# A change to a kernel

A Trainium2 kernel in raw Bass for eight cores. Each change is traced through the code before it is run; then its result is given, and at the end why.

## The inputs

From the reference program:

~~~python
D_MODEL = 1024
BATCH = 8
SEQ = 4096
DEPTH = 2
N_MIXERS = 2
D_FF = 2816
NORM_EPS = 1e-6
GLA_HEADS = 4
GLA_DK = D_MODEL // 2
GLA_DV = D_MODEL
GLA_HEAD_K = GLA_DK // GLA_HEADS
GLA_HEAD_V = GLA_DV // GLA_HEADS
GLA_GATE_RANK = 16
GLA_TAU = 16.0
GLA_CHUNK = 64
GLA_IN = 2 * GLA_DK + 2 * GLA_DV + GLA_GATE_RANK
DIFF_HEADS = 8
DIFF_HEAD_DIM = D_MODEL // (2 * DIFF_HEADS)
DIFF_V_DIM = 2 * DIFF_HEAD_DIM
DIFF_IN = 3 * D_MODEL
Q_BLOCK = 128
kernel_name = "hybrid_gla_diffattn_macaron"
def setup_inputs(seed: int = 0) -> dict:
    key = jax.random.key(seed)
    ks = iter(jax.random.split(key, 64))
    def w(shape, fan_in):
        return jax.random.normal(next(ks), shape, jnp.float32) * (fan_in ** -0.5)
    def gain(n):
        return 1.0 + 0.02 * jax.random.normal(next(ks), (n,), jnp.float32)
    def small(shape, s):
        return s * jax.random.normal(next(ks), shape, jnp.float32)
    inp = {"x": jax.random.normal(next(ks), (BATCH, SEQ, D_MODEL), jnp.float32)}
    inp["l0_norm_ffn1"] = gain(D_MODEL)
    inp["l0_ffn1_w_in"] = w((D_MODEL, 2 * D_FF), D_MODEL)
    inp["l0_ffn1_w_down"] = w((D_FF, D_MODEL), D_FF)
    inp["l0_norm_mix"] = gain(D_MODEL)
    inp["l0_gla_w_in"] = w((D_MODEL, GLA_IN), D_MODEL)
    inp["l0_gla_w_gate2"] = w((GLA_GATE_RANK, GLA_DK), GLA_GATE_RANK)
    inp["l0_gla_b_gate2"] = small((GLA_DK,), 0.1)
    inp["l0_gla_norm_out"] = gain(GLA_HEAD_V)
    inp["l0_gla_w_out"] = w((GLA_DV, D_MODEL), GLA_DV)
    inp["l0_norm_ffn2"] = gain(D_MODEL)
    inp["l0_ffn2_w_in"] = w((D_MODEL, 2 * D_FF), D_MODEL)
    inp["l0_ffn2_w_down"] = w((D_FF, D_MODEL), D_FF)
    inp["l1_norm_ffn1"] = gain(D_MODEL)
    inp["l1_ffn1_w_in"] = w((D_MODEL, 2 * D_FF), D_MODEL)
    inp["l1_ffn1_w_down"] = w((D_FF, D_MODEL), D_FF)
    inp["l1_norm_mix"] = gain(D_MODEL)
    inp["l1_diff_w_in"] = w((D_MODEL, DIFF_IN), D_MODEL)
    inp["l1_diff_lambda_q1"] = small((DIFF_HEAD_DIM,), 0.1)
    inp["l1_diff_lambda_k1"] = small((DIFF_HEAD_DIM,), 0.1)
    inp["l1_diff_lambda_q2"] = small((DIFF_HEAD_DIM,), 0.1)
    inp["l1_diff_lambda_k2"] = small((DIFF_HEAD_DIM,), 0.1)
    inp["l1_diff_norm_out"] = gain(DIFF_V_DIM)
    inp["l1_diff_w_out"] = w((D_MODEL, D_MODEL), D_MODEL)
    inp["l1_norm_ffn2"] = gain(D_MODEL)
    inp["l1_ffn2_w_in"] = w((D_MODEL, 2 * D_FF), D_MODEL)
    inp["l1_ffn2_w_down"] = w((D_FF, D_MODEL), D_FF)
    inp["final_norm"] = gain(D_MODEL)
    return inp
~~~

## The kernel

This version passes the check below. Parts that the changes do not touch are left out, as marked.

~~~python
import numpy as np
import ml_dtypes
from collections import Counter
from contextlib import ExitStack
import concourse.bass as bass
import concourse.mybir as mybir
from concourse.bass_utils import run_bass_kernel_spmd
F32 = mybir.dt.float32
BF16 = mybir.dt.bfloat16
ALU = mybir.AluOpType
AF = mybir.ActivationFunctionType
D = 1024
SEQ = 4096
DFF = 2816
NHC = DFF // 128
KC = D // 128
TT = 512
NS = TT // 128
NT = SEQ // TT
# ... lines 20 to 25 left out
DMA_LAT = 2.0
CAST_LAT = 4.5
# ... lines 28 to 44 left out
        self.key = (self.name, self.epoch)
# ... lines 46 to 48 left out
class Tl:
    def __init__(self, name, dsem=None):
        self.name = name
        self.w = None
        self.r = []
        self.dsem = dsem
        self.dead = False
        self.wt = 0.0
        self.rt = 0.0
        self.weng = None
        self.qr = []
        self.qw = []
        self.open = False
    def idle(self):
        return not (self.qr or self.qw or self.open)
class K:
    def __init__(self, nc, stack, dry):
# ... lines 66 to 73 left out
        self.sp = Eng(self, "sp", h[4])
        self.engs = {"pe": self.pe, "act": self.act, "dve": self.dve, "pool": self.pool, "sp": self.sp}
# ... lines 76 to 78 left out
        self.live = []
        self.dfree = 0.0
        self.rows = False
        self.train = []
    def new_sem(self, name):
# ... lines 84 to 86 left out
        return self.stack.enter_context(self.nc.semaphore(f"s_{name}_{self.nsem}"))
    def dsem(self, name):
        key = ("dma", name, self.nsem)
        self.semof[key] = self.new_sem("d" + name)
        self.dcnt[key] = 0
        return key
    def tile(self, name, dma=False):
        t = Tl(name)
        if dma:
            t.dsem = self.dsem(name)
        return t
    def view(self, name, lo, hi, dsem=None):
        t = Tl(name, dsem)
        t.lo, t.hi = lo, hi
        pend = {}
        for o in list(self.live):
            if o.lo < hi and lo < o.hi:
                if not o.idle():
                    raise RuntimeError(f"view {name} over {o.name} in use")
                for d in ([o.w] if o.w else []) + o.r:
                    if pend.get(d[0], 0) < d[1]:
                        pend[d[0]] = d[1]
# ... lines 109 to 114 stand in the diff
    def area_idle(self, lo, hi):
        return all(o.idle() for o in self.live if o.lo < hi and lo < o.hi)
    def _deps(self, eng, reads, writes):
        deps = {}
        for t in list(reads) + list(writes):
            if t.dead:
                raise RuntimeError(f"use of retired view {t.name}")
# ... lines 122 to 134 left out
    def _wait(self, eng, deps):
        for key, c in deps.items():
            if eng.ordered and key[0] == eng.name:
                continue
            if eng.known.get(key, 0) >= c:
                continue
            if key[0] != "dma":
                src = self.engs[key[0]]
                if key == src.key and c > src.count:
                    raise RuntimeError(f"wait on unissued inc: {eng.name} waits {key} {c} > {src.count}")
            if not self.dry:
                eng.h.wait_ge(self.semof[key], c)
            self.nwaits += 1
            eng.known[key] = c
            if key[0] != "dma":
                hk = self.engs[key[0]].hist.get((key, c))
                if hk:
                    for k2, c2 in hk.items():
                        if eng.known.get(k2, 0) < c2:
                            eng.known[k2] = c2
    def op(self, eng, fn, reads=(), writes=(), inc=True, us=0.2, rows=False):
        if eng.ordered and rows != self.rows:
            self.rows = rows
            us += MM_TURN
        st = eng.t
        for t in reads:
            if t.wt > st:
                st = t.wt
        for t in writes:
            if t.rt > st:
                st = t.rt
            if t.wt > st and not (eng.ordered and t.weng is eng):
                st = t.wt
        eng.t = st + us
        eng.busy += us
        vis = eng.t + eng.lat
        for t in reads:
            if vis > t.rt:
                t.rt = vis
        for t in writes:
            t.wt = vis
            t.weng = eng
        self.ninst += 1
        if not self.dry:
            self._wait(eng, self._deps(eng, reads, writes))
            ins = fn()
        if inc:
            if eng.count >= SEM_EPOCH and not eng.pending:
                eng.new_epoch()
            eng.count += 1
            if not self.dry:
                ins.then_inc(eng.sem, 1)
            my = (eng.key, eng.count)
            if not self.dry:
                eng.hist[my] = dict(eng.known)
            eng.pending = False
        else:
            my = (eng.key, eng.count + 1)
            eng.pending = True
        if not self.dry:
            for t in reads:
                t.r.append(my)
# ... lines 197 to 199 left out
    def dma(self, q, dst, src, pairs, us, train=False):
        assert dst.dsem is not None
        srcs = [] if src is None else (list(src) if isinstance(src, (list, tuple)) else [src])
        st = max([q.t] + [s.wt for s in srcs] + [dst.wt, dst.rt])
        ahead = self.train[-IN_FLIGHT] if train and len(self.train) >= IN_FLIGHT else None
        if ahead is not None:
            st = max(st, ahead[0])
        q.t = st + (0.6 if q is self.pool else 0.35 if q is self.act else 0.1)
        self.dfree = max(self.dfree, q.t) + us
        land = self.dfree + (CAST_LAT if q is self.pool else DMA_LAT)
        for s in srcs:
            s.rt = max(s.rt, land)
# ... lines 212 to 218 stand in the diff
        if ahead is not None and deps.get(ahead[1][0], 0) < ahead[1][1]:
            deps[ahead[1][0]] = ahead[1][1]
        self._wait(q, deps)
        sem = self.semof[dst.dsem]
        for o, i in pairs():
            q.h.dma_start(out=o, in_=i).then_inc(sem, 16)
            self.dcnt[dst.dsem] += 16
        my = (dst.dsem, self.dcnt[dst.dsem])
        for t in srcs:
            t.r.append(my)
        dst.w = my
        dst.r = []
        if train:
            self.train[-1][1] = my
class Op:
    __slots__ = ("eng", "body", "reads", "writes", "prio", "seq", "guard", "bank", "lazy")
    def __init__(self, eng, body, reads, writes, prio, seq, guard, bank, lazy):
        self.lazy = lazy
        self.eng, self.body, self.reads, self.writes = eng, body, reads, writes
        self.prio, self.seq, self.guard, self.bank = prio, seq, guard, bank
class Req:
    __slots__ = ("reads", "writes", "guard", "bank", "slots", "ctl", "alt")
    def __init__(self, reads=(), writes=(), guard=None, bank=False, slots=(), ctl=False, alt=None):
        self.reads, self.writes, self.guard = reads, writes, guard
        self.bank, self.slots, self.ctl, self.alt = bank, slots, ctl, alt
class Stream:
    def __init__(self, gen, prio, wait=0.0):
        self.gen, self.prio, self.wait = gen, prio, wait
# ... lines 247 to 256 left out
class Sched:
    def __init__(self, k, variant):
# ... lines 259 to 263 left out
        self.order = [k.pe, k.act, k.dve, k.pool, k.sp]
# ... lines 265 to 267 left out
    def post(self, eng, body, reads=(), writes=(), prio=5, guard=None, bank=False, lazy=None):
        self.seq += 1
        o = Op(eng, body, tuple(reads), tuple(writes), prio, self.seq, guard, bank, lazy)
        for t in o.reads:
            t.qr.append(o)
        for t in o.writes:
            t.qw.append(o)
        eng.ops.append(o)
        return o
    def hold(self, t):
        self.seq += 1
        o = Op(None, None, (), (t,), 0, self.seq, None, False, None)
        t.qw.append(o)
        return o
    def drop(self, o):
        for t in o.writes:
            t.qw.remove(o)
    def op_ready(self, o):
        if o.guard is not None and not o.guard():
            return None
        q = o.seq
# ... lines 289 to 296 stand in the diff
                    return None
            if t.wt > r:
                r = t.wt
        for t in o.writes:
            for x in t.qw:
                if x.seq < q:
                    return None
# ... lines 304 to 306 left out
            if t.wt > r:
                r = t.wt
            if t.rt > r:
                r = t.rt
# ... lines 311 to 317 left out
    def req_ready(self, q):
# ... lines 319 to 321 left out
        for key in q.slots:
# ... lines 323 to 327 left out
        for t in q.reads:
            if t.qw:
                return None
            if t.wt > r:
                r = t.wt
        for t in q.writes:
            if t.qw or t.qr or t.open:
                return None
            if t.rt > r:
                r = t.rt
            if t.wt > r and t.weng is not self.k.pe:
                r = t.wt
# ... lines 340 to 349 left out
    def best(self, e):
        cands = []
        for o in e.ops:
            r = self.op_ready(o)
            if r is not None:
                cands.append((r, o.prio, o.seq, o, None))
        if e is self.k.pe:
            for n, s in enumerate(self.streams):
# ... lines 358 to 360 left out
                if r is not None:
                    cands.append((r, s.prio, n, None, s))
                if s.req.alt is not None:
                    r = self.req_ready(s.req.alt)
                    if r is not None:
                        cands.append((r, LAST, n, None, s))
        if not cands:
            return None
        st = max(e.t, min(c[0] for c in cands))
        lim = st + 0.02
        cands = [c for c in cands if c[0] <= lim + (c[4].wait if c[4] and c[1] is not LAST else 0.0)]
        c = min(cands, key=lambda c: (c[1], c[0] + self.nudge(), c[2])) if len(cands) > 1 else cands[0]
        return max(st, c[0]), c
    def poll(self):
        again = True
        while again:
            again = False
            for s in list(self.streams):
# ... lines 379 to 384 left out
    def run(self):
        k = self.k
        while True:
# ... lines 388 to 395 left out
            _, e, (r, prio, n, o, s) = pick
# ... lines 397 to 413 left out
        left = [(e.name, len(e.ops)) for e in self.order if e.ops]
        if left or self.streams:
            raise RuntimeError(f"schedule stuck: {left}, {len(self.streams)} streams, t={k.pe.t}")
NRING = 15
NKV = 6
NTH = 3
NHB = 3
# ... lines 421 to 426 stand in the diff
NSLOT = W_DIFF + 16
SLOT = 2048
KVW = 512 + 4 * 130
def slot_len(sid):
    if sid < W_GLA and (sid % W_FFN) in (27, 33):
        return 1024
    if sid == W_GLA:
        return KC * GLA_R
    return SLOT
A_QT = 0
A_KV = A_QT + 8 * TT * 2
A_PT = A_KV + NKV * KVW * 2
# ... lines 439 to 447 left out
FFN_BYTES = NHC * TT * 2
WB = max(ATT_BYTES, GLA_BYTES, FFN_BYTES)
def ffn_slots(fi, part):
    b = fi * W_FFN
    return list(range(b, b + 22)) if part == "gu" else list(range(b + 22, b + 34))
def build_nc():
    wseq = program(None, None)[0]
    best = None
    for variant in range(24):
        nxt, t, _ = program(None, wseq, variant)
        if best is None or t < best[0]:
            best = (t, wseq, variant, nxt)
    _, _, variant, wseq = best
    for _ in range(2):
        nxt, t, _ = program(None, wseq, variant)
# ... lines 463 to 470 left out
def program(nc, wseq, variant=0):
# ... lines 472 to 474 left out
    PE, ACT, DVE, POOL, SP = k.pe, k.act, k.dve, k.pool, k.sp
    sc = Sched(k, variant)
    post = sc.post
# ... lines 478 to 484 left out
        def rearrange(self, p, **kw):
            return self
    fake = Fake()
    def din(name, shape, dt=F32):
        if dry:
            return fake
        return nc.dram_tensor(name, list(shape), dt, kind="ExternalInput").ap()
    x_d = din("x", [SEQ, D])
    out_d = fake if dry else nc.dram_tensor("out", [SEQ, D], F32, kind="ExternalOutput").ap()
    wpack_d = din("wpack", [NSLOT, 128, SLOT])
    ident_d = din("ident", [128, 128], BF16)
    trib_d = din("trib", [128, 128], BF16)
    mask_d = din("mask", [128, 128], BF16)
    norms_d = din("norms", [128, 7, KC])
# ... lines 499 to 504 left out
    kvc = fake if dry else nc.dram_tensor("kvc", [8, NT, 128, KVW], BF16).ap()
# ... lines 506 to 509 left out
    ident = sb("ident", [128, 128], BF16); t_ident = k.tile("ident", dma=True)
    trib = sb("trib", [128, 128], BF16); t_trib = k.tile("trib", dma=True)
    mask = sb("mask", [128, 128], BF16); t_mask = k.tile("mask", dma=True)
    norms = sb("norms", [128, 7, KC], F32); t_norms = k.tile("norms", dma=True)
# ... lines 514 to 519 left out
    t_xt = [[k.tile(f"xt{p}_{s}", dma=True) for s in range(NS)] for p in range(2)]
    hT = sb("hT", [128, 2, KC, TT], BF16)
    t_hT = [[k.tile(f"hT{p}_{s}") for s in range(NS)] for p in range(2)]
    wring = [sb(f"wring{i}", [128, SLOT], BF16) for i in range(NRING)]
    t_wring = [k.tile(f"wring{i}", dma=True) for i in range(NRING)]
    wst_sem = [k.dsem(f"wst{i}") for i in range(NRING)]
    whw_sem = [k.dsem(f"whw{i}") for i in range(NRING)]
    wsw_sem = [t.dsem for t in t_wring]
    hb = [sb(f"hb{i}", [128, D], BF16) for i in range(NHB)]
    t_hb = [k.tile(f"hb{i}") for i in range(NHB)]
    xin = sb("xin", [128, D], F32); t_xin = k.tile("xin", dma=True)
# ... lines 531 to 534 left out
    ssq = sb("ssq", [128, 2, NS, 4], F32)
    t_ssq = [[k.tile(f"ssq{p}_{s}") for s in range(NS)] for p in range(2)]
    rstd = sb("rstd", [128, 2, NS], F32)
    t_rstd = [[k.tile(f"rstd{p}_{s}") for s in range(NS)] for p in range(2)]
# ... lines 539 to 541 left out
    dec = sb("dec", [128, 2, NS, 4], F32)
    t_dec = [[k.tile(f"dec{p}_{s}") for s in range(NS)] for p in range(2)]
    sml = [sb(f"sml{i}", [128, 32], F32) for i in range(2)]
    t_sml = [[k.tile(f"sml{i}_{j}") for j in range(3)] for i in range(2)]
# ... lines 546 to 550 left out
    def carve(p, lo, nbytes, dt, pattern=None, **kw):
        lo += p * WB
        ap = work[:, lo // 2:(lo + nbytes) // 2]
        if dt == F32:
            ap = ap.bitcast(F32)
        if pattern:
            ap = ap.rearrange(pattern, **kw)
        return ap
    def view(p, name, lo, hi, dsem=None):
        return k.view(name, p * WB + lo, p * WB + hi, dsem)
    def settled(p, lo, hi):
        return Req(guard=lambda: k.area_idle(p * WB + lo, p * WB + hi), ctl=True)
    psall = fake if dry else stack.enter_context(nc.psum_tensor("ps_all", [128, 8, 512], F32))
    bank = [psall[:, i, :] for i in range(8)]
    t_bank = [k.tile(f"bank{i}") for i in range(8)]
    def bank_bf(i):
        return bank[i].bitcast(BF16).rearrange("p (a b) -> p a b", a=KC)
    lock = {"own": None}
    ALL, LOW = tuple(range(8)), (0, 1)
    def pick_bank():
        bi, bt = None, 0.0
        for i in (ALL if lock["own"] is None else LOW):
# ... lines 573 to 575 left out
            v = t.rt if t.weng is PE else max(t.wt, t.rt)
# ... lines 577 to 579 left out
    def pick_group(most, until):
        c = []
        for i in (ALL if lock["own"] is None else LOW)[1:]:
            t = t_bank[i]
            if not (t.open or t.qr or t.qw):
                c.append((t.rt if t.weng is PE else max(t.wt, t.rt), i))
# ... lines 586 to 588 left out
        return [i for n, (v, i) in enumerate(c[:most]) if n == 0 or v <= until], c[0][0]
    sc.pick_bank, sc.pick_group = pick_bank, pick_group
    def opened(b):
        t_bank[b].open = True
    def closed(b):
        t_bank[b].open = False
    R_EPS_D, R_EPS_GLA, R_EPS_DIFF = D * EPS, 256 * EPS, 128 * EPS
    def load(dst, t, src, us, prio=5, q=None, after=()):
        post(q or SP, lambda: k.dma(q or SP, t, after, lambda: [(dst, src)], us), reads=after, writes=[t], prio=prio)
    def load_x(t, s, after=()):
        p = t % 2
# ... lines 600 to 612 stand in the diff
            load(d_[:], t_, s_, 0.3, 2, after=[t_wring[6]])
        load(wg2b[:], t_wg2b, wg2b_d, 0.1, 6, POOL, after=[t_wring[6]])
    def dve(fn, reads=(), writes=(), us=0.2, prio=5, guard=None):
        post(DVE, lambda: k.op(DVE, fn, reads, writes, us=us), reads, writes, prio, guard)
    def act_(fn, reads=(), writes=(), us=0.2, prio=5):
        post(ACT, lambda: k.op(ACT, fn, reads, writes, us=us), reads, writes, prio)
    def pool(fn, reads=(), writes=(), us=0.2, prio=5):
        post(POOL, lambda: k.op(POOL, fn, reads, writes, us=us), reads, writes, prio)
    dve(lambda: nc.vector.memset(cst[:, 0:4], -0.5), writes=[t_cst])
    dve(lambda: nc.vector.memset(cst[:, 5:6], 1.0), writes=[t_cst])
    def scale_const(ap, t, v, us=0.3, prio=6):
        dve(lambda: nc.vector.tensor_scalar(out=ap, in0=ap, scalar1=v, scalar2=None, op0=ALU.mult),
            reads=[t], writes=[t], us=us, prio=prio)
    act_(lambda: nc.scalar.activation(out=cst[:, 6:7], in_=cst[:, 0:1], func=AF.Square),
         reads=[t_cst], writes=[t_cst], us=1.5, prio=0)
    scale_const(norms[:], t_norms, float(D) ** 0.5, prio=2)
    def late_setup():
# ... lines 630 to 642 left out
                                                 axis=mybir.AxisListType.X),
                    reads=[t_lamv], writes=[t_lams], prio=7)
            lam()
        act_(lambda: nc.scalar.activation(out=lams[:, 2:4], in_=lams[:, 0:2], func=AF.Exp),
             reads=[t_lams], writes=[t_lams], prio=7)
        dve(lambda: nc.vector.scalar_tensor_tensor(out=lams[:, 4:5], in0=lams[:, 3:4], scalar=-LAMBDA_INIT,
                                                   in1=lams[:, 2:3], op0=ALU.add, op1=ALU.subtract),
# ... lines 650 to 656 stand in the diff
        return ("s", sid) if t < 2 else (t, sid)
    def ring_load(key, i):
        sid = key[1]
        ln = slot_len(sid)
        tw = t_wring[i]
        if sid in t_scr:
            def go():
                tw.dsem = whw_sem[i]
                k.dma(SP, tw, t_scr[sid], lambda: [(wring[i][:, 0:ln], wscr[sid, :, 0:ln])],
                      ln * 256 / HW_RATE, train=True)
            post(SP, go, reads=[t_scr[sid]], writes=[tw], prio=3, lazy=LAZY[0])
        else:
# ... lines 669 to 675 stand in the diff
            def go():
                tw.dsem = wsw_sem[i]
                k.dma(POOL, tw, after, lambda: [(wring[i][:, 0:ln], wpack_d[sid, :, 0:ln])], ln * 256 / SW_RATE)
                ring["went"] += 1
            post(POOL, go, reads=after, writes=[tw], prio=5, lazy=LAZY[1],
                 guard=lambda: ring["went"] == n and (not 3 * W_FFN <= sid < W_GLA or ast[0]["st"]["ld"] >= 16))
            if n < FRESH or (sid >= W_DIFF and key[0] == "s"):
                return
            ts = Tl(f"scr{sid}", wst_sem[i])
            t_scr[sid] = ts
            post(SP, lambda: k.dma(SP, ts, tw, lambda: [(wscr[sid, :, 0:ln], wring[i][:, 0:ln])],
                                   ln * 256 / HW_RATE, train=True), reads=[tw], writes=[ts], prio=4, lazy=LAZY[2])
    def ring_issue():
        if wseq is None:
            return
        while ring["free"] and ring["pos"] < len(wseq):
            key = wseq[ring["pos"]]
            ring["pos"] += 1
            i = ring["free"].pop(0)
            ring["where"][key] = i
            ring_load(key, i)
    def slot_ready(key):
        i = ring["where"].get(key)
        if i is not None:
            t = t_wring[i]
            return None if t.qw else t.wt
        if wseq is not None or len(ring["free"]) < 3:
            return None
        per = 5.2 if key[0] == "s" else 1.8
        return max(t_wring[ring["free"][0]].rt + 2.6, ring["last"] + per)
    sc.slot_ready = slot_ready
    def take(key):
        if key not in ring["where"]:
            v = slot_ready(key)
            i = ring["free"].pop(0)
            t_wring[i].wt = ring["last"] = v
            ring["where"][key] = i
        if key not in seen:
            seen.add(key)
            acq.append(key)
            ring["users"][key] = 2 if key[0] == "s" else 1
        return ring["where"][key]
    def give(key):
        ring["users"][key] -= 1
        if ring["users"][key] == 0:
            ring["free"].append(ring["where"].pop(key))
            ring_issue()
    def post_stat(p, s, of):
        def body():
            k.op(ACT, lambda: nc.scalar.activation(out=junk[:], in_=xt[:, p, s, of * 512:(of + 1) * 512],
                                                   func=AF.Square, accum_out=ssq[:, p, s, of:of + 1]),
                 reads=[t_xt[p][s]], writes=[t_junk, t_ssq[p][s]], us=0.82)
        post(ACT, body, [t_xt[p][s]], [t_junk, t_ssq[p][s]], prio=4)
    def rstd_ops(out_ap, ss_ap, eps, n, ts, tw, us):
        k.op(POOL, lambda: nc.gpsimd.tensor_scalar(out=ss_ap, in0=ss_ap, scalar1=eps, scalar2=None, op0=ALU.add),
             reads=[ts], writes=[ts], us=0.23)
        k.op(POOL, lambda: nc.gpsimd.tensor_tensor(out=out_ap, in0=ss_ap, in1=cst[:, 0:n], op=ALU.pow),
             reads=[ts, t_cst], writes=[tw], us=us)
    def post_rstd(p, s):
# ... lines 735 to 742 left out
        post(POOL, body, [t_ssq[p][s], t_cst], [t_ssq[p][s], t_rstd[p][s]], prio=1)
    def post_tr(src_fn, t_src, p, s, n_idx, hold):
        t_src = t_src if isinstance(t_src, list) else [t_src]
        def body(b):
            pt = bank_bf(b)
            for kc in range(KC):
                k.op(PE, lambda: nc.tensor.transpose(pt[:, kc, :], src_fn(kc), ident[:]),
                     reads=t_src + [t_ident], writes=[t_bank[b]], inc=(kc == KC - 1), us=MM128)
# ... lines 751 to 761 left out
    def post_norm(p, s, n_idx, src=None):
        post_rstd(p, s)
        src, t_src = src or (xt[:, p, s, :], t_xt[p][s])
        hold = sc.hold(t_hT[p][s])
        def body():
            free = [i for i in range(NHB) if t_hb[i].idle()]
            i = min(free, key=lambda i: t_hb[i].rt)
            k.op(DVE, lambda: nc.vector.tensor_scalar(out=hb[i][:], in0=src,
                                                      scalar1=rstd[:, p, s:s + 1], scalar2=None, op0=ALU.mult),
                 reads=[t_rstd[p][s], t_src], writes=[t_hb[i]], us=0.76)
            post_tr(lambda kc: hb[i][:, kc * 128:(kc + 1) * 128], t_hb[i], p, s, n_idx, hold)
        post(DVE, body, [t_rstd[p][s], t_src], (), prio=3,
# ... lines 774 to 780 left out
    def early_norm(t, s):
        p = t % 2
        r0 = t * TT + s * 128
        post(SP, lambda: k.dma(SP, t_xin, None, lambda: [(xin[:], x_d[r0:r0 + 128, :])], 1.65),
             writes=[t_xin], prio=2)
        for of in range(2):
# ... lines 787 to 790 left out
            post(ACT, body, [t_xin], [t_junk, t_ssq[p][s]], prio=4)
        post_rstd(p, s)
        def body():
            free = [i for i in range(NHB) if t_hb[i].idle()]
            i = min(free, key=lambda i: t_hb[i].rt)
# ... lines 796 to 800 left out
        post(DVE, body, [t_rstd[p][s], t_xin], (), prio=3, guard=lambda: any(t.idle() for t in t_hb))
    def early_place(t):
        p = t % 2
        for s in range(NS):
            yield Req(guard=lambda: (t, s) in early, ctl=True)
            i = early[t, s]
            t_hb[i].open = False
            post_tr(lambda kc, i=i: hb[i][:, kc * 128:(kc + 1) * 128], t_hb[i], p, s, 0, sc.hold(t_hT[p][s]))
        early[t] = True
    normed = Counter()
    out_sems = [[k.dsem(f"out{p}_{s}") for s in range(NS)] for p in range(2)]
    last_out = []
    def pipe_done(t, s, of, n_idx):
# ... lines 814 to 822 left out
        dve(lambda: nc.vector.scalar_tensor_tensor(out=xt[:, p, s, :], in0=xt[:, p, s, :],
                                                   scalar=rstd[:, p, s:s + 1], in1=gf[:],
                                                   op0=ALU.mult, op1=ALU.mult),
            reads=[t_xt[p][s], t_rstd[p][s], t_gf], writes=[t_xt[p][s]], us=1.28, prio=4)
        r0 = t * TT + s * 128
        t_out = Tl(f"o{t}_{s}", out_sems[p][s])
        post(SP, lambda: k.dma(SP, t_out, t_xt[p][s], lambda: [(out_d[r0:r0 + 128, :], xt[:, p, s, :])], 1.65),
             reads=[t_xt[p][s]], writes=[t_out], prio=4)
        last_out.append(t_out)
        if t + 2 < NT:
            load_x(t + 2, s)
    def next_th():
        free = [i for i in range(NTH) if not t_th[i].open]
        return min(free, key=lambda i: (len(t_th[i].qr) + len(t_th[i].qw), t_th[i].rt))
    def ev_gate(b, lo=0, n=TT):
        q = next_th()
        tv = th[q][:, 0:n]
        act_(lambda: nc.scalar.activation(out=tv, in_=bank[b][:, lo:lo + n], func=AF.Tanh, scale=0.5),
             reads=[t_bank[b]], writes=[t_th[q], t_bank[b]], us=0.17 + n / 1200.0, prio=1)
        dve(lambda: nc.vector.scalar_tensor_tensor(out=tv, in0=tv, scalar=1.0, in1=bank[b][:, lo:lo + n],
                                                   op0=ALU.add, op1=ALU.mult),
            reads=[t_th[q], t_bank[b]], writes=[t_th[q], t_bank[b]], us=0.15 + n / 950.0, prio=0)
        closed(b)
# ... lines 846 to 857 stand in the diff
        yield settled(area, base, base + size)
        act = f["act"] = carve(area, base, size, BF16, "p (c t) -> p c t", c=NHC)
        t_act = f["t_act"] = [view(area, f"act{c}", base + c * n0 * 2, base + (c + 1) * n0 * 2) for c in range(NHC)]
        slots = ffn_slots(fi, "gu")
        src = t_hT[p][lo0 // 128:(lo0 + n0) // 128]
        def mm(b, i, u, kc, lo, n):
            w = wring[i][:].rearrange("p (kc c) -> p kc c", kc=KC)
            k.op(PE, lambda: nc.tensor.matmul(bank[b][:, lo:lo + n], lhsT=w[:, kc, u * 128:(u + 1) * 128],
                                              rhs=hT[:, p, kc, lo:lo + n], start=(kc == 0), stop=(kc == KC - 1)),
                 reads=[t_wring[i]] + t_hT[p][lo // 128:(lo + n) // 128], writes=[t_bank[b]], inc=(kc == KC - 1),
                 us=MM512 * n / 512)
        held = {}
        def evict(c, u, b):
            if u == 0:
                q = held[c] = ev_gate(b, lo0, n0)
                t_th[q].open = True
                return
            q = held.pop(c)
            dve(lambda: nc.vector.tensor_tensor(out=act[:, c, :], in0=bank[b][:, lo0:lo0 + n0], in1=th[q][:, 0:n0],
                                                op=ALU.mult),
                reads=[t_th[q], t_bank[b]], writes=[t_act[c], t_bank[b]], us=0.15 + n0 / 950.0, prio=0)
            closed(b)
# ... lines 880 to 886 stand in the diff
            for (c, u), b in zip(units, bs):
                key = f["key"](slots[c])
                yield Req(reads=t_hT[p][lo // 128:(lo + n) // 128], slots=(key,) if lo == lo0 else ())
                i = take(key)
                for kc in range(KC):
                    mm(b, i, u, kc, lo, n)
                if lo + n == lo0 + n0:
                    evict(c, u, b)
        for c, u in units[len(bs):]:
            if (c, u) == (NHC - 6, 0) and "hook" in f:
                f.pop("hook")()
            key = f["key"](slots[c])
            b = yield Req(reads=src, slots=(key,), bank=True)
            i = take(key)
            opened(b)
            for kc in range(4):
                mm(b, i, u, kc, lo0, n0)
            yield Req()
            for kc in range(4, 8):
                mm(b, i, u, kc, lo0, n0)
            evict(c, u, b)
    def ffn_down(t, fi, n_idx, f):
        p = t % 2
        act, t_act = f["act"], f["t_act"]
        slots = ffn_slots(fi, "down")
        for of in range(2):
            for s in f["ss"]:
                b = None
                c0 = s * 128 - f["lo"]
                end = s == f["ss"][-1]
                for j in range(6):
                    key = f["key"](slots[of * 6 + j])
                    cs = range(4 * j, min(NHC, 4 * j + 4))
                    v = yield Req(reads=[t_act[c] for c in cs], slots=(key,), bank=(j == 0))
# ... lines 921 to 924 left out
                    for c in cs:
                        k.op(PE, lambda: nc.tensor.matmul(bank[b][:], lhsT=act[:, c, c0:c0 + 128],
                                                          rhs=wring[i][:, (c % 4) * 512:(c % 4 + 1) * 512],
# ... lines 928 to 932 left out
                def ev(b=b, s=s, of=of):
                    dve(lambda: nc.vector.scalar_tensor_tensor(out=xt[:, p, s, of * 512:(of + 1) * 512],
# ... lines 935 to 937 left out
                        reads=[t_bank[b], t_xt[p][s]], writes=[t_xt[p][s], t_bank[b]], us=0.69, prio=0)
# ... lines 939 to 941 left out
    def feat_unit(t, key, cc, b, kcs=range(KC)):
        p = t % 2
        i = take(key)
        w = wring[i][:].rearrange("p (kc c) -> p kc c", kc=KC)
        for kc in kcs:
            k.op(PE, lambda: nc.tensor.matmul(bank[b][:], lhsT=w[:, kc, cc * 128:(cc + 1) * 128],
                                              rhs=hT[:, p, kc, :], start=(kc == 0), stop=(kc == KC - 1)),
                 reads=[t_wring[i]] + t_hT[p], writes=[t_bank[b]], inc=(kc == KC - 1), us=MM512)
    def feat_proj(t, sids, consumer, first=0):
        p = t % 2
        for c in range(first, 2 * len(sids)):
            key = wkey(t, sids[c // 2])
            b = yield Req(reads=t_hT[p], slots=(key,), bank=True)
            opened(b)
            feat_unit(t, key, c % 2, b, range(4))
            yield Req()
# ... lines 958 to 964 left out
        for hf, ss, tag in passes or [(hf, range(NS), None) for hf in range(2)]:
# ... lines 966 to 1007 left out
        key = wkey(t, W_GLA)
# ... lines 1009 to 1063 left out
    def gla_proj(t):
# ... lines 1065 to 1079 left out
        bs = yield Req(reads=t_hT[p], slots=(wkey(t, W_GLA + 1),), bank=4)
# ... lines 1081 to 1089 left out
        yield Req(guard=lambda: g["b"] == NS, ctl=True)
# ... lines 1091 to 1100 left out
        g.update(qd=qd, t_qd=t_qd, ki=ki, t_ki=t_ki)
# ... lines 1102 to 1110 left out
        g.update(vv=vv, t_vv=t_vv, sr=sr, t_sr=t_sr)
# ... lines 1112 to 1125 left out
    def gla_core(t):
# ... lines 1127 to 1157 left out
        def S2(s):
# ... lines 1159 to 1184 left out
            for j in range(2):
                b = yield Req(reads=[t_kt[am], t_vv[s][j]], bank=True)
# ... lines 1187 to 1204 left out
        for s in range(NS):
            if s + 1 < NS:
                yield from S1(s + 1)
            yield from S2(s)
    def gla_fin(t):
        p = t % 2
        g = gst[t]
        for n in range(2 * NS):
            s, j = n // 2, n % 2
            yield Req(guard=lambda: g["o"] > n and g["r"] >= 4 * j + s + 1, ctl=True)
            sr, t_sr, osb, to = g["sr"], g["t_sr"], g["osb"][n % 3], g["t_osb"][n % 3]
            def norm(s=s, j=j, osb=osb, to=to, m=gsm[n % 2], tm=t_gsm[n % 2]):
                for h in range(2):
                    def sq(h=h):
                        act_(lambda: nc.scalar.activation(out=junk[:, 0:256], in_=osb[:, h, :],
# ... lines 1220 to 1222 left out
                post(POOL, lambda: rstd_ops(m[:, 4:6], m[:, 0:2], R_EPS_GLA, 2, tm, tm, 0.71),
# ... lines 1224 to 1233 left out
            if j == 1:
                def tr(s=s):
                    hold = sc.hold(t_hT[p][s])
                    post_tr(lambda kc: sr[:, s, kc * 128:(kc + 1) * 128], t_sr[s], p, s, None, hold)
                tr()
                g["tr"] += 1
    kst_sem = [[k.dsem(f"kst{p}_{i}") for i in range(8)] for p in range(2)]
    vst_sem = [[[k.dsem(f"vst{p}_{i}_{h}") for h in range(4)] for i in range(2)] for p in range(2)]
    kv_sem = [[k.dsem(f"kv{p}_{i}") for i in range(NKV)] for p in range(2)]
    t_kc, t_vc = {}, {}
    ast = {}
    def diff_proj(t):
        p = t % 2
        yield settled(p, 0, ATT_BYTES)
        qT = carve(p, A_QT, 8 * TT * 2, BF16, "p (h t) -> p h t", h=8)
        t_qT = [view(p, f"qT{h}", A_QT + h * TT * 2, A_QT + (h + 1) * TT * 2) for h in range(8)]
        VB = 4 * 4 * 130 * 2
        vst = [carve(p, A_PT + i * VB, VB, BF16, "p (h s c) -> p h s c", h=4, s=4) for i in range(2)]
        vst_flat = [carve(p, A_PT + i * VB, VB, BF16, "p (h c) -> p h c", h=4) for i in range(2)]
        t_vst = [view(p, f"vst{i}", A_PT + i * VB, A_PT + (i + 1) * VB) for i in range(2)]
        kv = [carve(p, A_KV + i * KVW * 2, KVW * 2, BF16) for i in range(NKV)]
        t_kv = [view(p, f"kv{i}", A_KV + i * KVW * 2, A_KV + (i + 1) * KVW * 2, dsem=kv_sem[p][i])
# ... lines 1256 to 1262 stand in the diff
                if (h, b) not in t_kc or (h, b) not in t_vc:
                    break
                n = st["ld"] % NKV
                st["ld"] += 1
                def go(n=n, h=h, b=b):
                    k.dma(SP, t_kv[n], [t_kc[h, b], t_vc[h, b]], lambda: [(kv[n][:, :], kvc[h, b, :, :])], 1.1)
                post(SP, go, [t_kc[h, b], t_vc[h, b]], [t_kv[n]], prio=2)
        kv_issue()
        ast[t] = dict(qT=qT, t_qT=t_qT, kv=kv, t_kv=t_kv, its=its, st=st, kv_issue=kv_issue)
        for i in range(2):
# ... lines 1273 to 1284 stand in the diff
                        post(ACT, lambda: k.dma(ACT, tv, t_vst[hf],
                                               lambda: [(kvc[h, t, :, 512:KVW], vst_flat[hf][:, hh, :])], 0.7),
                             [t_vst[hf]], [tv], prio=2)
                    st_()
        def q_cons(c, b):
            st["q"] += 1
# ... lines 1291 to 1296 stand in the diff
            post(ACT, lambda: k.dma(ACT, tk, t_qT[c], lambda: [(kvc[c, t, :, 0:512], qT[:, c, :])], 0.7),
                 [t_qT[c]], [tk], prio=2)
            kv_issue()
        yield from tok_proj(t, [W_DIFF + 8 + j for j in range(4)], v_cons)
        yield from feat_proj(t, [W_DIFF + 4 + j for j in range(4)], k_cons)
        ast[t]["kids"] = Stream(attention(t), (1, 2))
        sc.streams.append(ast[t]["kids"])
        yield from feat_proj(t, [W_DIFF + j for j in range(4)], q_cons)
    def att_its(t):
        its = []
        for g in range(2):
            for h in range(8):
                u = []
                for b in range(t + 1):
# ... lines 1311 to 1314 left out
                    for n, (kb, dg) in enumerate(prs):
                        u.append(dict(g=g, h=h, b=b, kb=kb, diag=dg, kvf=(n == 0), kvl=(n == len(prs) - 1),
# ... lines 1317 to 1321 left out
    def attention(t):
        p = t % 2
        a = ast[t]
        qT, t_qT, kv, t_kv, its, st = a["qT"], a["t_qT"], a["kv"], a["t_kv"], a["its"], a["st"]
        yield settled(p, A_PT, ATT_BYTES)
        yield Req(guard=lambda: lock["own"] is None and st["ld"] > 0 and st["q"] > 0, ctl=True)
        me = ("att", t)
        lock["own"] = me
        pT = [carve(p, A_PT + i * 2048, 2048, BF16, "p (m q) -> p m q", m=2) for i in range(3)]
        t_pT = [view(p, f"pT{i}", A_PT + i * 2048, A_PT + (i + 1) * 2048) for i in range(3)]
        osb = [carve(p, A_OSB + i * 2080, 2080, F32, "p (j m c) -> p j m c", j=2, m=2) for i in range(2)]
        t_osb = [view(p, f"osb{i}", A_OSB + i * 2080, A_OSB + (i + 1) * 2080) for i in range(2)]
        og = carve(p, A_OG, 4096, BF16, "p (j c) -> p j c", j=2)
        t_og = [view(p, f"dog{j}", A_OG + j * 2048, A_OG + (j + 1) * 2048) for j in range(2)]
# ... lines 1336 to 1339 left out
        def exps(n):
# ... lines 1341 to 1343 left out
            act_(lambda: nc.scalar.activation(out=pT[pi][:, :, 0:ncol], in_=psall[:, b0:b0 + 2, 0:ncol],
# ... lines 1345 to 1354 left out
            st["nqk"] = n + 1
        def qk(n):
# ... lines 1357 to 1361 left out
            for kk in range(2):
                for m in range(2):
# ... lines 1364 to 1366 left out
                    k.op(PE, lambda: nc.tensor.matmul(psall[:, b0 + m, kk * 256:kk * 256 + w], lhsT=lhs,
                                                      rhs=qT[m * 64:(m + 1) * 64, h, qs:qs + w],
                                                      start=True, stop=True),
                         reads=[t_kv[ki], t_qT[h]], writes=[t_bank[b0 + m]], inc=(kk == 1),
# ... lines 1371 to 1396 left out
        def pv_gen():
            un = -1
            for n in range(N):
# ... lines 1400 to 1405 left out
                for kk in range(2):
                    for j in range(2):
# ... lines 1408 to 1414 left out
                        for m in range(2):
                            v = kv[ki][:, 512 + (it["kb"] + kk) * 130:512 + (it["kb"] + kk) * 130 + 129]
                            k.op(PE, lambda: nc.tensor.matmul(obv[j][:, m, 0:129], lhsT=pT[pi][:, m, c0:c0 + 128],
                                                              rhs=v, start=(it["first"] and kk == 0 and m == 0),
                                                              stop=(lastj and m == 1), skip_group_check=True),
                                 reads=[t_pT[pi], t_kv[ki]], writes=[t_bank[6 + j]], inc=(m == 1), us=MM128)
                st["npv"] = n + 1
                if late_exp and n + 1 >= late_exp[0] - 2:
                    exps(late_exp.pop())
                if it["kvl"]:
                    st["rel"] += 1
# ... lines 1426 to 1429 left out
            lock["own"] = None
        soon = (0, 0) if t < 3 else (4, 3)
        def fin(un):
# ... lines 1433 to 1446 left out
            post(DVE, small, [to, t_lams], [ts[0], ts[1]], prio=soon[1])
# ... lines 1448 to 1457 left out
            for j in range(2):
                def sq(j=j):
                    act_(lambda: nc.scalar.activation(out=junk[:, 0:128], in_=o[:, j, 0, 0:128], func=AF.Square,
# ... lines 1461 to 1463 left out
            post(POOL, lambda: rstd_ops(sm[:, 12:14], sm[:, 8:10], R_EPS_DIFF, 2, ts[2], ts[2], 0.71),
# ... lines 1465 to 1472 left out
            if h == 7:
                g = un // 8
                for j in range(2):
                    def tr(j=j):
                        hold = sc.hold(t_hT[p][2 * g + j])
                        post_tr(lambda kc: og[:, j, kc * 128:(kc + 1) * 128], t_og[j], p, 2 * g + j, None, hold)
                        st["tr"] += 1
                    tr()
# ... lines 1481 to 1483 left out
        yield Req(guard=lambda: all(s.done for s in kids), ctl=True)
    marks = []
    def mark(t, name):
        marks.append((t, name, k.pe.t))
    main = {}
    def urgent(t, on):
        if t in main:
            main[t].prio = (1, 2 + t) if on else base_prio(t)
    late = set()
    def base_prio(t):
        return (2, t + (2 if t in late else 0))
    def tile_gen(t):
        mark(t, "ffn0")
# ... lines 1497 to 1503 stand in the diff
        yield from gla_proj(t)
        mark(t, "gout")
        yield from out_proj(t, [W_GLA + 13 + j for j in range(4)], 2, lambda s: gst[t]["tr"] > s)
        mark(t, "ffn1")
        yield from ffn_gu(t, 1, f)
        yield from ffn_down(t, 1, 3, f)
        mark(t, "ffn2")
# ... lines 1511 to 1515 left out
        if t == NT - 1:
            sc.streams.append(Stream(tail_gen(t, 0), (2, t + 2)))
# ... lines 1518 to 1522 left out
        yield from out_proj(t, [W_DIFF + 12 + j for j in range(4)], 5, lambda s: ast[t]["st"]["tr"] > s,
# ... lines 1524 to 1528 left out
        if t + 2 < NT:
            for s in range(2, NS):
                early_norm(t + 2, s)
            sc.streams.append(Stream(early_place(t + 2), (1, 2)))
# ... lines 1533 to 1536 left out
    def tail_gen(t, g):
        f = half(t, g)
        yield from out_proj(t, [W_DIFF + 12 + j for j in range(4)], 5, lambda s: ast[t]["st"]["tr"] > s, (g,))
# ... lines 1540 to 1543 left out
    def start(t):
        s = Stream(tile_gen(t), (2, t))
        main[t] = s
        sc.streams.append(s)
    for t in range(2):
        for s in range(NS):
# ... lines 1550 to 1563 left out
def _consts():
# ... lines 1565 to 1567 left out
    return {"ident": bf(np.eye(128)), "trib": bf(np.where(s <= t, -1.0 / 16.0, 0.0)),
# ... lines 1569 to 1571 left out
def pack_weights(f):
    w = np.zeros((NSLOT, 128, SLOT), np.float32)
# ... lines 1574 to 1586 left out
        for of in range(2):
# ... lines 1588 to 1590 left out
        for hf in range(2):
# ... lines 1592 to 1631 left out
~~~

## The check

Each version is built for the chip and then run in the instruction-level simulator with its race detector on. The run must end, and the outputs must be finite and agree with the reference within bounds. A version can fail by a data race, a semaphore race, a deadlock, NaN or inf, wrong values, a read of memory that it has not written, or a refusal by the build. The simulator fills memory that was never written with NaN and refuses most reads of bytes that still belong to an earlier tile.

## Change 1, to the kernel above

~~~diff
--- before.py
+++ after.py
@@ -109,6 +109,12 @@
                 t.rt = max(t.rt, o.wt, o.rt)
                 self.live.remove(o)
                 o.dead = True
+                for a, b in ((o.lo, lo), (hi, o.hi)):
+                    if a < b:
+                        rest = Tl(o.name)
+                        rest.lo, rest.hi, rest.w, rest.r = a, b, o.w, list(o.r)
+                        rest.wt, rest.rt = o.wt, o.rt
+                        self.live.append(rest)
         t.r = list(pend.items())
         self.live.append(t)
         return t
@@ -212,7 +218,7 @@
         dst.wt = land
         dst.weng = None
         if train:
-            self.train.append([land, None])
+            self.train.append([land, None, q.t])
         if self.dry:
             return
         deps = self._deps(q, srcs, [dst])
@@ -289,8 +295,10 @@
         r = 0.0
         if o.lazy is not None:
             r = self.k.dfree - o.lazy
-            if o.eng is self.k.sp and len(self.k.train) >= IN_FLIGHT:
-                r = max(r, self.k.train[-IN_FLIGHT][0])
+            if o.eng is self.k.sp and self.k.train:
+                r = max(r, self.k.train[-1][2] + SPACING)
+                if len(self.k.train) >= IN_FLIGHT:
+                    r = max(r, self.k.train[-IN_FLIGHT][0])
         for t in o.reads:
             for x in t.qw:
                 if x.seq < q:
@@ -421,6 +429,7 @@
 FRESH = 12
 LAZY = (4.0, 3.0, 1.5)
 IN_FLIGHT = 4
+SPACING = 2.6
 W_FFN = 34
 W_GLA = 4 * W_FFN
 W_DIFF = W_GLA + 17
@@ -600,13 +609,17 @@
         r0 = t * TT + s * 128
         post(SP, lambda: k.dma(SP, t_xt[p][s], after, lambda: [(xt[:, p, s, :], x_d[r0:r0 + 128, :])], 1.65),
              reads=after, writes=[t_xt[p][s]], prio=1)
+    stg = [carve(q, FFN_BYTES, SLOT * 4, F32) for q in range(2)]
+    t_stg = [view(q, f"stg{q}", FFN_BYTES, FFN_BYTES + SLOT * 4, dsem=k.dsem(f"stg{q}")) for q in range(2)]
+    load_x(0, 0)
+    load(ident[:], t_ident, ident_d, 0.1, 1)
+    load(norms[:], t_norms, norms_d, 0.1, 1)
+    load(stg[0], t_stg[0], wpack_d[0, :, :], 3.3, 1)
+    for s in range(1, NS):
+        load_x(0, s)
+    load(stg[1], t_stg[1], wpack_d[1, :, :], 3.3, 1)
     for s in range(NS):
-        load_x(0, s)
-        if s == 0:
-            load(ident[:], t_ident, ident_d, 0.1, 1)
-            load(norms[:], t_norms, norms_d, 0.1, 1)
-    for s in range(NS):
-        load_x(1, s, [t_xt[1][s - 1] if s else t_xt[0][3]])
+        load_x(1, s, [t_xt[1][s - 2] if s > 1 else t_xt[0][2 + s]])
     def load_consts():
         for d_, t_, s_ in ((mask, t_mask, mask_d), (trib, t_trib, trib_d), (ggout, t_ggout, ggout_d),
                            (lamv, t_lamv, lam_d), (dgout, t_dgout, dgout_d), (gf, t_gf, gfin_d)):
@@ -650,7 +663,7 @@
             reads=[t_lams], writes=[t_lams], prio=7)
     t_scr = {}
     ring = {"free": list(range(NRING)), "where": {}, "users": {}, "pos": 0, "last": 6.0, "cast": 0, "went": 0}
-    begin = [t_xt[0][2], t_xt[0][3]]
+    begin = {2: t_xt[0][2], 3: t_xt[0][3]}
     acq = []
     seen = set()
     def wkey(t, sid):
@@ -669,7 +682,12 @@
             n = ring["cast"]
             ring["cast"] += 1
             after = []
-            if n < len(begin):
+            if n < len(stg):
+                act_(lambda: nc.scalar.copy(out=wring[i][:, 0:ln], in_=stg[n][:, 0:ln]),
+                     reads=[t_stg[n]], writes=[tw], us=1.9, prio=1)
+                ring["went"] += 1
+                return
+            if n in begin:
                 after = [begin[n]]
             elif n < NRING:
                 after = [t_wring[n - 2]]
@@ -846,12 +864,12 @@
         return q
     def whole(t):
         return dict(lo=0, n=TT, area=t % 2, base=0, key=lambda sid: wkey(t, sid), ss=range(NS),
-                    parts=((0, 256), (256, 128), (384, 128)))
+                    parts=((0, 256), (256, 128), (384, 128)), most=4)
     def half(t, g):
         tag = t + 200 if g == 0 else t
         return dict(lo=256 * g, n=256, area=(t + 1 - g) % 2, base=FFN_BYTES if g == 0 else 0,
                     key=lambda sid: (tag, sid), ss=(2 * g, 2 * g + 1),
-                    parts=((256 * g, 128), (256 * g + 128, 128)))
+                    parts=((256 * g, 128), (256 * g + 128, 128)), most=4)
     def ffn_gu(t, fi, f):
         p, lo0, n0, area, base = t % 2, f["lo"], f["n"], f["area"], f["base"]
         size = NHC * n0 * 2
@@ -880,7 +898,7 @@
             t_th[q].open = False
             give(f["key"](slots[c]))
         units = [(c, u) for c in range(NHC) for u in range(2)]
-        bs = yield Req(reads=src[0:f["parts"][0][1] // 128], slots=(f["key"](slots[0]),), bank=4)
+        bs = yield Req(reads=src[0:f["parts"][0][1] // 128], slots=(f["key"](slots[0]),), bank=f["most"])
         for b in bs:
             opened(b)
         for lo, n in f["parts"]:
@@ -1256,7 +1274,9 @@
                 for i in range(NKV)]
         its = att_its(t)
         blks = [(it["h"], it["b"]) for it in its if it["kvf"]]
-        st = {"ld": 0, "rel": 0, "nqk": 0, "npv": 0, "cur": -1, "q": 0, "tr": 0}
+        own = NKV if t == 0 else 0
+        kvall = carve(p, A_KV, NKV * KVW * 2, BF16, "p (n w) -> p n w", n=NKV)
+        st = {"ld": own, "rel": 0, "nqk": 0, "npv": 0, "cur": -1, "q": 0, "tr": 0}
         def kv_issue():
             while st["ld"] < len(blks) and st["ld"] < st["rel"] + NKV:
                 h, b = blks[st["ld"]]
@@ -1273,12 +1293,21 @@
             def ones(i=i):
                 dve(lambda: nc.vector.memset(vst[i][:, :, :, 128:130], 1.0), writes=[t_vst[i]], us=0.2)
             ones()
+        if own:
+            dve(lambda: nc.vector.memset(kvall[:, :, 512:KVW].rearrange("p n (s c) -> p n s c", s=4)[:, :, :, 128:130],
+                                         1.0), writes=t_kv, us=0.2)
         def v_cons(hf, s, b):
-            act_(lambda: nc.scalar.copy(out=vst[hf][:, :, s, 0:128],
-                                        in_=bank[b].rearrange("p (h c) -> p h c", h=4)),
-                 reads=[t_bank[b]], writes=[t_vst[hf], t_bank[b]], us=0.59, prio=1)
+            n = min(4, max(0, own - 4 * hf))
+            src = bank[b].rearrange("p (h c) -> p h c", h=4)
+            if n:
+                act_(lambda: nc.scalar.copy(out=kvall[:, 4 * hf:4 * hf + n, 512 + s * 130:512 + s * 130 + 128],
+                                            in_=src[:, 0:n, :]),
+                     reads=[t_bank[b]], writes=t_kv[4 * hf:4 * hf + n] + [t_bank[b]], us=0.17 + n * 0.105, prio=1)
+            if n < 4:
+                act_(lambda: nc.scalar.copy(out=vst[hf][:, n:4, s, 0:128], in_=src[:, n:4, :]),
+                     reads=[t_bank[b]], writes=[t_vst[hf], t_bank[b]], us=0.17 + (4 - n) * 0.105, prio=1)
             if s == NS - 1:
-                for hh in range(4):
+                for hh in range(n, 4):
                     def st_(hh=hh):
                         h = hf * 4 + hh
                         tv = t_vc[h, t] = Tl(f"vc{h}_{t}", vst_sem[p][hf][hh])
@@ -1291,6 +1320,13 @@
             dve(lambda: nc.vector.tensor_copy(out=qT[:, c, :], in_=bank[b][:]),
                 reads=[t_bank[b]], writes=[t_qT[c], t_bank[b]], us=0.69, prio=0)
         def k_cons(c, b):
+            if c < own:
+                act_(lambda: nc.scalar.copy(out=kvall[:, c, 0:512], in_=bank[b][:]),
+                     reads=[t_bank[b]], writes=[t_kv[c], t_bank[b]], us=0.59, prio=1)
+                tk = t_kc[c, t] = t_vc[c, t] = Tl(f"kc{c}_{t}", kst_sem[p][c])
+                post(ACT, lambda: k.dma(ACT, tk, t_kv[c], lambda: [(kvc[c, t, :, :], kvall[:, c, :])], 1.1),
+                     [t_kv[c]], [tk], prio=2)
+                return
             act_(lambda: nc.scalar.copy(out=qT[:, c, :], in_=bank[b][:]),
                  reads=[t_bank[b]], writes=[t_qT[c], t_bank[b]], us=0.59, prio=1)
             tk = t_kc[c, t] = Tl(f"kc{c}_{t}", kst_sem[p][c])
@@ -1497,7 +1533,10 @@
         f = whole(t)
         if t > 1:
             yield Req(guard=lambda: t in early, ctl=True)
+        if t == 0:
+            f.update(parts=tuple((i * 128, 128) for i in range(NS)), most=2)
         yield from ffn_gu(t, 0, f)
+        f.update(parts=whole(t)["parts"], most=4)
         sc.streams.append(Stream(gate_pre(t), (1, 2 + t)))
         yield from ffn_down(t, 0, 1, f)
         mark(t, "gproj")
~~~

### Trace

1. The hunks in order.
- `view` re-registers the uncovered ends of a retired view.
- `train` entries gain `q.t`.
- Lazy SP ops get a `SPACING` floor of 2.6.
- Two fp32 stages `stg` are carved at `FFN_BYTES` in each work area, with two semaphores. The start loads are reordered.
- `begin` becomes a dict.
- The first two ring loads become ACT copies.
- `most` replaces the literal 4.
- Tile 0 of `diff_proj` writes K and V of heads 0 to 5 into `t_kv` and stores them with one DMA each.
- Tile 0's first FFN uses four 128-column parts and two banks.

2. `view` remainders. Can one be lost or wrongly block? The loop walks `list(self.live)`, so an appended `rest` is not revisited, and its range lies outside [lo, hi). It carries `o.w` and a copy of `o.r`. Its `qr`, `qw` and `open` are empty, so `idle()` is true and neither `area_idle` nor the RuntimeError can be triggered by it. The old object is retired as before. Later views get more waits, all on instructions already issued, so no cycle is added.

3. `train`. `self.train[-1][1] = my` still hits index 1. `ahead[0]` and `ahead[1]` keep their places, and the dry run returns before it uses `ahead[1]`. In `op_ready`, index 2 is `q.t`. The term only raises a modelled time; it never returns None, so nothing gets stuck.

4. Stage space. `FFN_BYTES` is 22*512*2 = 22528, and the stage ends at 22528 + 8192 = 30720. The existing half tile puts 22*256*2 = 11264 bytes at the same base, ending at 33792. The attention areas sum to 8192 + 12384 + 6144 + 4160 + 4096 = 34976, if the left-out offsets follow their carves. The stage fits and allocates no new SBUF.

Do the first FFNs collide with it? Tile 0 and tile 1 views cover 0..22528 of areas 0 and 1, below the stage. Later views inherit the stage's DMA write and ACT read through `pend`.

5. Do the stages hold the slots that the copies expect? `stg[0]` is `wpack_d[0]` and `stg[1]` is `wpack_d[1]`, while `ring_load` uses `n`, not `sid`. The order comes from `acq`, appended in `take` when a key is first seen. Tile 0 takes ("s",0) for units (0,0) and (0,1), then ("s",1). Tile 1 has the same "s" keys and also begins with 0. So whichever main stream runs first, the order is 0, then 1. `slot_len` is 2048 for both. The contents match.

The copy is fp32 SBUF to bf16 SBUF on ScalarE, legal. It reads `t_stg[n]`, whose load was posted earlier, and writes `tw`, so PE waits for ACT's increment. Leaving `tw.dsem` alone is harmless: the next `go` sets it.

6. Ring guard. `went` is raised when the copies for n=0 and n=1 are posted, giving 2. Cast n=2 needs `went == 2`, which is met. Its `after` is `t_xt[0][2]`, n=3 takes `t_xt[0][3]`, and n=4 takes `t_wring[2]`. Each has an earlier posted writer. The copies returned before scratch storing, but n < `FRESH` returned there already, so no `t_scr` entry is missing.

7. Start loads. `load_x(1, s)` depends on `t_xt[0][2]`, `t_xt[0][3]`, `t_xt[1][0]` and `t_xt[1][1]` for s = 0..3. All are posted before their use. `carve`, `view` and `load` are defined above the new lines.

8. First FFN group of tile 0. With `most` = 2, the units are (0,0) and (0,1) in two banks. The parts are (0,128) up to (384,128), and `lo + n == lo0 + n0` holds only at 384+128 = 512. Each part runs all eight kc steps before the next part opens. By the Trainium skill's PSUM page, `first_mm` clears bits over the bank but not data, so the finished columns survive.

`evict` for u=0 then u=1 gives back slot 0 once. The remaining units start at (1,0). The later transposes of s=1..3 need a bank while two are open; six remain. The line that hands `bank` to `pick_group` is left out, but that function takes `most` as a number. The update after `ffn_gu` restores three parts and 4.

9. Tile 0 V path. hf=0 gives n = min(4,6) = 4: one ACT copy into `kvall[:, 0:4, 512+s*130 : +128]`, source [128,4,128]. hf=1 gives n = 2: slots 4 and 5, then `vst[1][:, 2:4, s, 0:128]` from `src[:, 2:4, :]`. Stores run only for hh = 2, 3, heads 6 and 7.

Who writes columns 128:130 of each group? The `kvall` memset with writes `t_kv` covers n = 0..5, s = 0..3; `vst`'s own memset covers the other two. That makes 4*130 = 520 columns, and K fills 0:512, so all 1032 columns are written before a slot is stored.

10. Are several writers of one `t_kv` ordered? Each is a posted write in seq order: memset (DVE), four V copies (ACT), K copy (ACT). Besides counts already in `eng.known`, `_wait` skips only for `eng.ordered` engines, and PE is the one treated so in `op`'s matmul turn accounting. The skip lines for ACT are not all printed, but DMA stores from ACT-written `qT` rely on the same recorded `w`. The store reads `t_kv[c]` after the K copy, whose wait chain contains the V copies and the memset.

11. Slot numbering. Tile 0's blocks are heads 0..7 for g=0, then 0..7 for g=1, 16 in all. With `ld` = 6, slot h holds head h for 0..5. The next load is head 6 into slot 6%6 = 0, allowed once `rel` = 1. A middle one is block 8, head 0 again, into slot 2, read from `kvc[0,0]`. The last is block 15, head 7, into slot 3. So `ld` reaches 16, which the weight guard `>= 16` needs. The load into slot 0 waits for PE's reads and for the store's read, recorded in `t_kv[0].r`.

12. Does the early return in `k_cons` lose something? It skips `kv_issue()`, but until `rel` > 0 the test 6 < 0+6 is false. Heads 6 and 7 fall through. Attention begins after all K units, so (6,0) is in both dicts at the first release. `t_kc` and `t_vc` sharing one Tl puts the same DMA read in its lists twice; the removal lines are left out for `post` but pair with the appends.

13. Semaphore reuse. `kst_sem[0][c]` is used at tile 0 (16) and tile 2 (32). Can tile 2's increment meet tile 0's wait? The tile 0 store is in `t_kv[c].r`. The reload of that slot in tile 0's attention waits for 16 on SP before it is issued, and tile 2's projections come only after that attention. The two are never in flight together.

14. Is attention's guard too weak with `ld` = 6 at once? It also needs `st["q"] > 0`, and its stream is created after K. Its matmuls name `t_kv[ki]` and `t_qT[h]`, and `_deps` waits for their writers. Q copies for heads 0 to 5 no longer follow a store from `qT`; for 6 and 7 the store's read is still in `t_qT[c].r`.

15. Weighing. No fault was found. The riskiest new access is the whole-row store from `kvall[:, c, :]` and PE's direct read of those slots. It is closed by the `writes=t_kv` memset and the posted reads of `t_kv[c]`. What remains open is the left-out handling of `bank=2`. The forecast is that the build completes and the outputs agree.

Verdict before the run: it passes the check (chance of passing: 87 in 100).

### Result

The version passed the check. It also gave the right result on a Trainium2 chip.

## Why change 1 passed

A near version failed with a data race:

~~~text
RaceCondition: Single-core race (core 0)
WRITE(sb_work) without proper synchronization with prior op READ(sb_work) that updates s_dvst0_1_3_101 to 16, but this WRITE only waited on s_dvst0_1_3_101 >= 0. The prior op is SDMA packets on HWDGE queue of Activation (qActDynamicHW) engines 0,1,2,3,4,5,6,7,8,9,10,11,12,13,14,15 (#0 on engine 0).
Prior Instruction I-8371 : ACT DMACopy out=[dt.bfloat16@kvc_set+7397888:[[1032, 128], [1, 520]]] in=[dt.bfloat16@sb_work_set+13928:[[34976, 128], [1, 520]]] queue=qActDynamicHW mode=Copy oob_is_err=True cce_op=AluOpType.bypass single_packet=False ant_dge_precooked=True  update:S[s_dvst0_1_3_101]+=16
[cut]
~~~

From that version to this one:

~~~diff
--- before.py
+++ after.py
@@ -110,4 +110,10 @@
                 self.live.remove(o)
                 o.dead = True
+                for a, b in ((o.lo, lo), (hi, o.hi)):
+                    if a < b:
+                        rest = Tl(o.name)
+                        rest.lo, rest.hi, rest.w, rest.r = a, b, o.w, list(o.r)
+                        rest.wt, rest.rt = o.wt, o.rt
+                        self.live.append(rest)
         t.r = list(pend.items())
         self.live.append(t)
~~~

The tightest place is the hand-over of tile 0's `vst[1]` to attention. With `A_PT` at 20576, `vst[1]` covers bytes 24736 to 28896. `pT[2]` covers 24672 to 26720, so its view retires `vst1` whole. If `A_OSB` follows the `pT` buffers, `osb[0]` begins at 26720. Without remainders it finds no live owner there and inherits nothing, although head 7's V store still reads that strip.

The near version shows this. Source element 13928 is byte 27856, which is 24736 + 3*1040, the strip of `hh` = 3. The row of 34976 elements is two areas of 34976 bytes. Destination 7397888 is 56*132096 + 512, the V part of head 7, tile 0. The printed part of the message does not name the WRITE; likely it is the first write of `osb[0]`, with no wait on `s_dvst0_1_3_101`.

`rest.lo, rest.hi, rest.w, rest.r = a, b, o.w, list(o.r)` keeps 26720 to 28896 live with the store's semaphore, so the next view takes it into `pend`. The need for this comes from the code; the Trainium skill's DMA page adds that only the full 16 means that the data has landed.

The kernel before the change had the same gap. Its heads 0 to 5 went through DRAM first; the printed lines do not settle its protection.

The trace in hindsight. The forecast was right, but no step decided it on the real risk. Step 2 shows that remainders carry `o.w` and `o.r` and cannot block; it never asks which later view needs them. Step 4 has the sum 34976 but does not set `pT[2]` against `vst[1]`. Step 15 ranks the whole-row store from `kvall` as riskiest, while the near version broke at the reuse of `vst[1]`. The recounts hold: 33792, 34976, 520 + 512 = 1032, 15%6 = 3.

Step 8 rested on the left-out bank choice, step 10 partly on left-out lines and on existing stores, step 12 on left-out removal lines. The result settles the open doubt about `bank=2` for this build, and the chip run agrees.

To carry over. When a change lets buffers be reused earlier, take each view that only partly covers an older one and check that the uncovered bytes keep the old owner's pending DMA reads until the next view claims them.
